# A change to a kernel

A Trainium2 kernel in Tile. Each change is traced through the code before it is run; then its result is given, and at the end why.

## The inputs

From the reference program:

~~~python
D_MODEL = 1024
BATCH = 1
SEQ = 256
DEPTH = 2
DEC_BATCH = 1
DEC_SEQ = 2048
PAST_LEN = 512
GRID_W = 64
N_MIXERS = 2
N_CONV_LAYERS = (DEPTH + 1) // 2
N_NA_LAYERS = DEPTH // 2
CONV_WIDTH = D_MODEL
CONV_K = 31
N_HEADS = 16
HEAD_DIM = D_MODEL // N_HEADS
NA_WIDTH = N_HEADS * HEAD_DIM
NA_ROW_WIN = 8
NA_COL_WIN = 16
Q_BLOCK = 128
EPS = 1e-6
NEG_INF = -1e30
kernel_name = 'hybrid_conv_natten_prefix_dit_step'
_drawn_inputs = setup_inputs
def setup_inputs(seed: int = 0) -> dict:
    key = jax.random.key(seed)
    ks = jax.random.split(key, 20)
    f32 = jnp.float32
    nrm = lambda k, shape, s: jax.random.normal(k, shape, f32) * s
    return {
        'x_prompt': nrm(ks[0], (BATCH, SEQ, D_MODEL), 1.0),
        'x_sample': nrm(ks[1], (DEC_BATCH, DEC_SEQ, D_MODEL), 1.0),
        'c': nrm(ks[2], (DEC_BATCH, D_MODEL), 1.0),
        'cache_k': nrm(ks[3], (DEC_BATCH, N_NA_LAYERS, PAST_LEN, N_HEADS, HEAD_DIM), 1.0),
        'cache_v': nrm(ks[4], (DEC_BATCH, N_NA_LAYERS, PAST_LEN, N_HEADS, HEAD_DIM), 1.0),
        'c_ctx': nrm(ks[5], (D_MODEL,), 1.0),
        'norm_g': 1.0 + nrm(ks[6], (DEPTH, D_MODEL), 0.02),
        'ada_w': nrm(ks[7], (DEPTH, D_MODEL, 3 * D_MODEL), 0.5 * D_MODEL ** -0.5),
        'ada_b': nrm(ks[8], (DEPTH, 3 * D_MODEL), 0.02),
        'conv_w_in': nrm(ks[9], (N_CONV_LAYERS, D_MODEL, 3 * CONV_WIDTH), D_MODEL ** -0.5),
        'conv_dw_w': nrm(ks[10], (N_CONV_LAYERS, CONV_K, CONV_WIDTH), CONV_K ** -0.5),
        'conv_dw_b': nrm(ks[11], (N_CONV_LAYERS, CONV_WIDTH), 0.02),
        'conv_ln_g': 1.0 + nrm(ks[12], (N_CONV_LAYERS, CONV_WIDTH), 0.02),
        'conv_ln_b': nrm(ks[13], (N_CONV_LAYERS, CONV_WIDTH), 0.02),
        'conv_w_out': nrm(ks[14], (N_CONV_LAYERS, CONV_WIDTH, D_MODEL), CONV_WIDTH ** -0.5),
        'na_w_in': nrm(ks[15], (N_NA_LAYERS, D_MODEL, 4 * NA_WIDTH), D_MODEL ** -0.5),
        'na_rpb': nrm(ks[16], (N_NA_LAYERS, N_HEADS, 2 * NA_ROW_WIN - 1, 2 * NA_COL_WIN - 1), 0.1),
        'na_w_out': nrm(ks[17], (N_NA_LAYERS, NA_WIDTH, D_MODEL), NA_WIDTH ** -0.5),
        'final_g': 1.0 + nrm(ks[18], (D_MODEL,), 0.02),
    }
def setup_inputs(seed=0):
    import zlib
    import numpy as np
    out = dict(_drawn_inputs(seed))
    spreads = {}
    factors = {'cache_k': 5.229,
     'cache_v': 4.376,
     'norm_g': 2.965,
     'conv_dw_b': 8.0,
     'conv_ln_g': 8.0,
     'conv_ln_b': 8.0,
     'na_rpb': 64.0,
     'final_g': 8.202}
    for name, (base, spread) in spreads.items():
        noise = np.random.default_rng([zlib.crc32(name.encode()), seed]).standard_normal(out[name].shape)
        drawn = base * np.exp(spread * noise) if base else spread * noise
        out[name] = __import__('jax').numpy.asarray(drawn.astype(out[name].dtype))
    for name, factor in factors.items():
        out[name] = (out[name] * factor).astype(out[name].dtype)
    return out
~~~

## The kernel

This version passes the check below. Parts that the changes do not touch are left out, as marked.

~~~python
from contextlib import ExitStack
import numpy as np
import concourse.bass as bass
import concourse.tile as tile
from concourse import mybir
from concourse._compat import with_exitstack
from concourse.masks import make_identity
F32 = mybir.dt.float32
F32R = mybir.dt.float32r
BF16 = mybir.dt.bfloat16
AF = mybir.ActivationFunctionType
ALU = mybir.AluOpType
AX = mybir.AxisListType
P = 128
D = 1024
NK = D // P
NPR = 256
NSA = 2048
NTOK = NPR + NSA
TAPS = 31
HALF = TAPS // 2
GAP = NPR + HALF
VCOLS = GAP + NSA
EPS = 1e-6
NH = 16
DH = 64
GW = 64
KR = 8
KC = 16
# ... lines 30 to 32 left out
BIAS_ROWS = 15
BIAS_COLS = 48
RPB_PAD = 160
KEY_ROWS = [(0, 11), (4, 15), (12, 15), (20, 12)]
JFIRST = [0, 1, 3, 4]
JKIND = [0, 1, 1, 2]
JBIAS = [16, 8, 8, 0]
GKIND = [0, 1, 1, 2]
class Kern:
    def __init__(self, ctx, tc, io):
        self.tc, self.nc, self.io = tc, tc.nc, io
        self.ctx = ctx
        self.cp = ctx.enter_context(tc.tile_pool(name="consts", bufs=1))
        self.dr = ctx.enter_context(tc.tile_pool(name="scratch", bufs=1, space=bass.MemoryType.DRAM))
        d = lambda name, shape: self.dr.tile(shape, F32, name=name, tag=name)
        self.zc_d = d("zc_d", [D, NTOK])
        self.vc_d = d("vc_d", [D, VCOLS])
        self.x1_d = d("x1_d", [NTOK, D])
# ... lines 51 to 57 stand in the diff
        self.gate_d = d("gate_d", [2, 2, D])
        self.rpb_d = d("rpb_d", [NH, P, BIAS_ROWS, BIAS_COLS])
    def round_pool(self, out, src):
        self.nc.gpsimd.tensor_scalar(out=out, in0=src, scalar1=1.0, scalar2=1.0, op0=ALU.mult, op1=ALU.mult)
    def rest_pool(self, lo, src, hi):
        self.nc.gpsimd.tensor_tensor(out=lo, in0=src, in1=hi.bitcast(F32), op=ALU.subtract)
    def rest_dve(self, lo, src, hi):
        self.nc.vector.tensor_tensor(out=lo, in0=src, in1=hi.bitcast(F32), op=ALU.subtract)
    def t4(self, dt, name, shape=None):
        return self.sp.tile(shape or [P, NK, P], dt, tag="t4", name=name)
    def st(self, dt, name, shape):
        return self.sp.tile(shape, dt, tag="st", name=name)
    def slot(self, dt, name, shape):
        return self.sp.tile(shape, dt, tag="slot", name=name)
    def mm_bank(self, name, tag="mm"):
        return self.ps.tile([P, 512], F32, tag=tag, name=name)
    def tok_rows(self, src, t0, n):
        return (self.io["x_prompt"] if src == "p" else self.io["x_sample"])[0, t0 : t0 + n, :]
    def col(self, src, t0):
        return t0 if src == "p" else NPR + t0
    def constants(self):
        nc, cp, io = self.nc, self.cp, self.io
# ... lines 80 to 82 left out
        nc.vector.memset(self.ones, 1.0 / D)
# ... lines 84 to 86 left out
        rows = self.st(F32, "vrows", [NK * len(names), P])
        for i, (nm, r) in enumerate(names):
            v = io[nm] if nm == "c_ctx" else io[nm][r]
            nc.sync.dma_start(rows[NK * i : NK * i + NK, :], v.rearrange("(k p) -> k p", p=P))
        nc.scalar.activation(rows[0 : 2 * NK, :], rows[0 : 2 * NK, :], AF.Silu)
        pt = self.mm_bank("vec_ps")
        nr = NK * len(names)
        nc.tensor.transpose(pt[:, :nr], rows, self.ident[:nr, :nr])
        self.vecs = cp.tile([P, len(names), NK], F32, tag="vecs", name="vecs")
        nc.vector.tensor_copy(self.vecs.rearrange("p a k -> p (a k)"), pt[:, :nr])
        self.cs = cp.tile([P, NK, 2], F32, tag="cs", name="cs")
        nc.vector.tensor_copy(self.cs, self.vecs[:, 0:2, :].rearrange("p g k -> p k g"))
        self.norm_g = [self.vecs[:, 2, :], self.vecs[:, 3, :]]
        self.dw_b, self.ln_g, self.ln_b = (self.vecs[:, i, :] for i in (4, 5, 6))
        wrow = self.slot(F32, "dw_rows", [TAPS, D])
        nc.sync.dma_start(wrow, io["conv_dw_w"][0])
        self.dw = cp.tile([P, NK, TAPS], F32, tag="dw", name="dw")
        pt = self.mm_bank("dw_ps")
        for k in range(NK):
            nc.tensor.transpose(pt[:, TAPS * k : TAPS * k + TAPS], wrow[:, k * P : k * P + P], self.ident[:TAPS, :TAPS])
        nc.vector.tensor_copy(self.dw.rearrange("p k t -> p (k t)"), pt[:, : NK * TAPS])
# ... lines 108 to 110 left out
    def ada_bias(self, i):
        b = self.slot(F32, f"adab{i}", [2, 3 * D])
        self.nc.sync.dma_start(b, self.io["ada_b"][i].unsqueeze(0).broadcast_to([2, 3 * D]))
        return b
    def ada_chunk(self, i, c, b):
        nc = self.nc
        w = self.slot(F32, f"adaw{i}_{c}", [P, NK, 512])
        nc.sync.dma_start(w, self.io["ada_w"][i][:, c * 512 : c * 512 + 512].rearrange("(k p) n -> p k n", p=P))
        pm = self.mm_bank(f"ada_ps{i}_{c}")
        for k in range(NK):
            nc.tensor.matmul(pm[:2, :], self.cs[:, k, :], w[:, k, :], start=k == 0, stop=k == NK - 1)
        m = self.st(F32, f"adam{i}_{c}", [2, 512])
        nc.vector.tensor_tensor(out=m, in0=pm[:2, :], in1=b[:, c * 512 : c * 512 + 512], op=ALU.add)
        return m
    def ada_cols(self, i, b):
        nc = self.nc
        for c in range(4):
            m = self.ada_chunk(i, c, b)
            pt = self.mm_bank(f"adat_ps{i}_{c}", "tr")
# ... lines 130 to 144 left out
    def spread_row(self, tile, row):
        self.nc.sync.dma_start(tile, row.unsqueeze(0).broadcast_to([P, D]))
        return tile
# ... lines 148 to 159 left out
    def modulated(self, xts, layer, g, hi, lo, c0, name, rest):
        nc = self.nc
        n = P * len(xts)
        for k in range(NK):
            pt = self.mm_bank(f"{name}_t{k}", "tr")
# ... lines 165 to 170 left out
    def hblock(self, layer, src, t0, n):
        name = f"h{layer}_{src}{t0}"
        if n == 512:
            hi, lo = (self.slot(F32R, f"{name}_{s}", [P, NK, n]) for s in ("hi", "lo"))
        else:
# ... lines 176 to 179 left out
            hi, lo = both[:, 0], both[:, 1]
# ... lines 181 to 193 left out
    def weight(self, w, c0, name):
        nc = self.nc
        raw = self.t4(F32, name + "_w")
        nc.sync.dma_start(raw, w[:, c0 : c0 + P].rearrange("(k p) n -> p k n", p=P))
        hi, lo = self.t4(F32R, name + "_wh"), self.t4(F32R, name + "_wl")
# ... lines 199 to 202 left out
    def project(self, out, w, h):
        wh, wl = w
        hh, hl = h
# ... lines 206 to 209 left out
    def conv_in(self, chunk, blocks, during=()):
        nc, io = self.nc, self.io
# ... lines 212 to 226 left out
        for ct in range(NK):
# ... lines 228 to 241 left out
            for part in (1, 0, 2):
                prefetch()
                w = ready.pop(0)
                for src, t0, n, hi, lo in blocks:
                    pm = self.mm_bank(f"ci_ps{chunk}_{ct}_{part}_{src}{t0}")
                    self.project(pm[:, :n], w, (hi, lo))
                    dst = u[:, pos[src, t0] : pos[src, t0] + n]
# ... lines 249 to 273 left out
    def conv_ops(self, chunk, ct, u, c0, c1, v0):
        nc = self.nc
        n = c1 - c0
        nm = f"cv{chunk}_{ct}_{c0}"
        state = {}
        def side():
            acc = self.up.tile([P, n], F32, tag="side", name=nm + "_p", bufs=4)
# ... lines 281 to 297 left out
            v = self.up.tile([P, n], F32, tag="side", name=nm + "_v", bufs=4)
# ... lines 299 to 302 left out
    def conv_norm(self, src, t0, early=False):
        nc = self.nc
        nm = f"ln_{src}{t0}"
        if early:
            work = lambda t: self.t4(F32, nm + t)
            bank = lambda t: self.mm_bank(nm + t, "tr")
        else:
            work = lambda t: self.xp.tile([P, NK, P], F32, tag="ln", name=nm + t, bufs=4)
            bank = lambda t: self.pc.tile([P, 512], F32, tag="ln", name=nm + t, bufs=2)
# ... lines 312 to 322 left out
        pm = bank("_mu")[:, :P]
# ... lines 324 to 327 left out
        pv = bank("_var")[:, :2]
# ... lines 329 to 342 left out
        self.round_pool(yh, v)
        self.rest_pool(yl, v, yh)
        return yh, yl
    def out_weight(self, w, name):
        nc = self.nc
        hi = [self.slot(F32R, f"{name}_h{i}", [P, NK // 2, D]) for i in range(2)]
        lo = [self.slot(F32R, f"{name}_l{i}", [P, NK // 2, D]) for i in range(2)]
        for k in range(NK):
            raw = self.t4(F32, f"{name}_raw{k}", [P, D])
            nc.sync.dma_start(raw, w[k * P : k * P + P, :])
            i, q = divmod(k, NK // 2)
            nc.scalar.copy(hi[i][:, q, :], raw)
            self.rest_pool(lo[i][:, q, :], raw, hi[i][:, q, :])
        return [hi[k // 4][:, k % 4, :] for k in range(NK)], [lo[k // 4][:, k % 4, :] for k in range(NK)]
    def conv_out(self, w, blocks, prepare, ready):
# ... lines 358 to 360 left out
        todo = [(src, t0 + s) for src, t0, n in blocks for s in range(0, n, P)][len(ready) :]
        def prefetch():
            if todo:
                ready.append(self.conv_norm(*todo.pop(0)))
        while len(ready) < 2:
            prefetch()
        for src, t0, n in blocks:
            if prepare:
                b = self.hblock(1, src, t0, n)
                res.append(b)
            g = 0 if src == "p" else 1
            for s in range(0, n, 256):
                xts = []
                for u in range(2):
# ... lines 375 to 377 left out
                    xt = self.t4(F32, f"x1_{src}{a}", [P, D])
                    nc.sync.dma_start(xt, self.tok_rows(src, a, P))
                    for h in range(2):
                        cs = slice(h * 512, h * 512 + 512)
                        pm = self.mm_bank(f"co_{src}{a}_{h}")
                        for k in range(NK):
                            nc.tensor.matmul(pm, yh[:, k, :], wh[k][:, cs], start=k == 0, stop=False)
                            nc.tensor.matmul(pm, yh[:, k, :], wl[k][:, cs], start=False, stop=False)
                            nc.tensor.matmul(pm, yl[:, k, :], wh[k][:, cs], start=False, stop=k == NK - 1)
                        o = self.st(F32, f"co_o{src}{a}_{h}", [P, 512])
                        with self.tc.high_priority():
                            nc.vector.tensor_tensor(out=o, in0=pm, in1=self.gate[g][:, cs], op=ALU.mult)
                        nc.vector.tensor_tensor(out=xt[:, cs], in0=xt[:, cs], in1=o, op=ALU.add)
                    c = self.col(src, a)
                    nc.sync.dma_start(self.x1_d[c : c + P, :], xt)
                    if prepare:
                        xts.append(self.unit_rms(xt, f"n1_{src}{a}"))
                if prepare:
                    self.modulated(xts, 1, g, b[3], b[4], s, f"m1_{src}{t0 + s}", self.rest_dve)
        return res
    def layer1_block(self, src, t0, n):
        nc = self.nc
        b = self.hblock(1, src, t0, n)
        for s in range(0, n, 256):
            xts = []
            for u in range(2):
                a = t0 + s + u * P
                xt = self.xp.tile([P, D], F32, tag="ln", name=f"x1r_{src}{a}", bufs=4)
                c = self.col(src, a)
                nc.sync.dma_start(xt, self.x1_d[c : c + P, :])
                xts.append(self.unit_rms(xt, f"n1_{src}{a}"))
            self.modulated(xts, 1, 0 if src == "p" else 1, b[3], b[4], s, f"m1_{src}{t0 + s}", self.rest_dve)
        return b
    def spread_bias(self):
        src = self.io["rpb_pad"]
        nr, ncl = 2 * KR - 1, 2 * KC - 1
        for qr in range(8):
            for qc in range(16):
# ... lines 416 to 424 stand in the diff
                nm = f"wv{c}_{q}_{blocks[0][:2]}"
                raw = self.t4(F32, nm + "_raw", [P, NK // 2, 256])
                r0 = q * (D // 2)
                c0 = 2 * D + c * 256
                nc.sync.dma_start(raw, w_in[r0 : r0 + D // 2, c0 : c0 + 256].rearrange("(k p) n -> p k n", p=P))
                hi, lo = (self.t4(F32R, f"{nm}_{t}", [P, NK // 2, 256]) for t in ("h", "l"))
                with self.tc.high_priority():
                    nc.scalar.copy(hi, raw)
                    self.rest_pool(lo, raw, hi)
                wh += [hi[:, k, :] for k in range(NK // 2)]
                wl += [lo[:, k, :] for k in range(NK // 2)]
            for src, t0, n, hi, lo in blocks:
                for s in range(0, n, P):
                    pm = self.mm_bank(f"v_ps{c}_{src}{t0 + s}")[:, :256]
                    for k in range(NK):
                        h = hi[:, k, s : s + P]
# ... lines 441 to 457 stand in the diff
                    self.project(pm, w, (hi, lo))
                    a = self.col(src, t0)
                    if part == 1:
                        self.keys(ct, src, t0, n, pm, nm)
                        continue
                    f = self.st(F32, nm + "_f", [P, n])
                    if part == 3:
                        with self.tc.high_priority():
                            nc.scalar.activation(f, pm, AF.Silu)
                        nc.sync.dma_start(self.zn_d[rows, a : a + n], f)
                        continue
                    fo, po = f, pm
                    if src == "s":
                        fo = f.rearrange("p (j r c) -> p r j c", j=4, c=16)
                        po = pm.rearrange("p (r j c) -> p r j c", j=4, c=16)
                    with self.tc.high_priority():
                        nc.scalar.activation(fo, po, AF.Copy, scale=DH ** -0.5)
                    fh, fl = (self.st(F32R, f"{nm}_{s}", [P, n]) for s in ("h", "l"))
                    self.round_pool(fh, f)
# ... lines 477 to 482 stand in the diff
        if src == "p" or n == 512:
            nc.sync.dma_start(dst[rows, a : a + n], f)
            return
        g0 = self.col(src, t0 // 512 * 512)
        r0 = t0 % 512 // GW
        nr = n // GW
        d = dst[rows, g0 : g0 + 512].rearrange("p (j r c) -> p j (r c)", j=4, c=16)[:, :, r0 * 16 : (r0 + nr) * 16]
        nc.sync.dma_start(d, f.rearrange("p (j x) -> p j x", j=4))
    def keys(self, ct, src, t0, n, pm, nm):
        nc = self.nc
        kh, kl = (self.st(F32R, f"{nm}_{s}", [P, n]) for s in ("h", "l"))
        if src == "p":
            f = self.st(F32, nm + "_f", [P, n])
            nc.scalar.copy(f, pm)
            self.round_pool(kh, f)
            self.rest_pool(kl, f, kh)
            pt = self.mm_bank(nm + "_t", "tr")
            for u in range(n // P):
                nc.tensor.transpose(pt[:, u * P : u * P + P], f[:, u * P : u * P + P], self.ident)
            o = self.st(F32, nm + "_o", [P, n])
            nc.vector.tensor_copy(o, pt[:, :n])
            nk = self.io["new_cache_k"][0, 0].rearrange("(u t) h d -> t u (h d)", t=P)
            nc.sync.dma_start(nk[:, :, ct * P : ct * P + P], o.rearrange("p (u c) -> p u c", c=P))
        else:
            nc.scalar.copy(kh, pm)
            self.rest_dve(kl, pm, kh)
        a = self.col(src, t0)
        self.store_keys(self.ks_d, ct, a, n, kh, kl)
    def store_keys(self, dst, ct, a, n, kh, kl):
        for i in range(2):
            h = 2 * ct + i
            sl = slice(i * DH, i * DH + DH)
            self.nc.sync.dma_start(dst[h, i, :, a : a + n], kh[sl, :].bitcast(F32))
            self.nc.sync.dma_start(dst[h, 1 - i, :, a : a + n], kl[sl, :].bitcast(F32))
    def context_keys(self):
        nc, io = self.nc, self.io
        src = io["cache_k"][0, 0].rearrange("(u t) h d -> u t (h d)", t=P)
        rows = []
        for u in range(NCTX // P):
            t = self.t4(F32, f"ck{u}", [P, D])
            nc.sync.dma_start(t, src[u])
            rows.append(t)
        for ct in range(NK):
            pt = self.mm_bank(f"ck_t{ct}", "tr")
            for u, t in enumerate(rows):
                nc.tensor.transpose(pt[:, u * P : u * P + P], t[:, ct * P : ct * P + P], self.ident)
            kh, kl = (self.st(F32R, f"ck_{s}{ct}", [P, NCTX]) for s in ("h", "l"))
            nc.scalar.copy(kh, pt)
            self.rest_dve(kl, pt, kh)
            self.store_keys(self.kc_d, ct, 0, NCTX, kh, kl)
    def phase1(self):
        tc = self.tc
        with ExitStack() as c:
            self.sp = Tagged(c.enter_context(tc.tile_pool(name="sp", bufs=1)), {"slot": 7, "t4": 10, "st": 7})
            self.sm = c.enter_context(tc.tile_pool(name="sm", bufs=3))
            self.ps = c.enter_context(tc.tile_pool(name="ps", bufs=2, space=bass.MemoryType.PSUM))
            with tc.tile_pool(name="convp", bufs=2) as self.up, tc.tile_pool(name="acc", bufs=2, space=bass.MemoryType.PSUM) as self.pc:
# ... lines 540 to 544 left out
                self.gate = [self.spread_row(self.t4(F32, f"gate0_{g}", [P, D]), self.gate_d[0, g]) for g in range(2)]
                B = []
                self.conv_in(0, A, {ct: lambda t=t: B.append(self.layer0_block("s", t, 512)) for ct, t in ((4, 1024),)})
                with tc.high_priority():
                    B.append(self.layer0_block("s", 1536, 512))
                ready = []
                self.conv_in(1, B, {7: lambda: ready.extend(self.conv_norm("p", t, True) for t in (0, P))})
            with tc.tile_pool(name="extra", bufs=1) as self.xp, tc.tile_pool(name="lnps", bufs=1, space=bass.MemoryType.PSUM) as self.pc:
                b = self.ada_bias(1)
                self.ada_cols(1, b)
                self.ada_gate(1, b)
                self.spread_bias()
                self.context_keys()
                w = self.out_weight(self.io["conv_w_out"][0], "co")
                h = self.conv_out(w, [("p", 0, 256), ("s", 0, 512), ("s", 512, 256)], True, ready)
# ... lines 560 to 592 stand in the diff
        nc, T = self.nc, self.T
        self.ck, self.cv = [], []
        for h in range(8 * hg, 8 * hg + 8):
            k = T("ck", [P, NCTX], F32R, f"ck{h}")
            nc.sync.dma_start(k.bitcast(F32), self.kc_d[h].rearrange("s d t -> (s d) t"))
            self.ck.append(k)
        src = self.io["cache_v"][0, 0].rearrange("(u t) h d -> u t (h d)", t=P)
# ... lines 600 to 622 stand in the diff
        nc.sync.dma_start(x, (self.x2_d if hg else self.x1_d)[rows, :])
        wh, wl = w
        yh, yl = y
        for h in range(2):
            cs = slice(h * 512, h * 512 + 512)
            pm = self.bank("mm", f"{nm}_{h}", 1)
            for k in range(4):
                a, b = yh(k)[:, c0 : c0 + P], yl(k)[:, c0 : c0 + P]
                nc.tensor.matmul(pm, a, wh[:, k, cs], start=k == 0, stop=False)
                nc.tensor.matmul(pm, a, wl[:, k, cs], start=False, stop=False)
# ... lines 633 to 640 stand in the diff
        r = self.rms_scale(x, nm)
        nc.vector.scalar_tensor_tensor(out=x, in0=x, scalar=r, in1=fg, op0=ALU.mult, op1=ALU.mult)
        nc.sync.dma_start(dst, x)
    def queries(self, h, a, n, nm):
        nc, T = self.nc, self.T
        q = T("qh", [P, n], F32R, nm + "_qh")
        src = self.qh_d[h * DH : h * DH + DH, a : a + n]
        for i in range(2):
            nc.sync.dma_start(q[i * DH : i * DH + DH, :].bitcast(F32), src)
        return q
    def scores(self, out, q, ql, k, odd):
        half = slice(DH, P) if odd else slice(0, DH)
        self.nc.tensor.matmul(out, q, k, start=True, stop=False)
        self.nc.tensor.matmul(out, ql[half], k[half], start=False, stop=True)
    def head_out(self, o, of, odd, n, nm):
        nc = self.nc
        own, other = (slice(DH, P), slice(0, DH)) if odd else (slice(0, DH), slice(DH, P))
        t = self.T("st", [P, n], F32, nm + "_t")
        nc.scalar.copy(t[own], o[other, :n])
        nc.vector.tensor_tensor(out=of[own], in0=o[own, :n], in1=t[own], op=ALU.add)
    def prompt_attention(self, hg):
        nc, T = self.nc, self.T
        ys = []
        for pr in range(4):
            ct = 4 * hg + pr
# ... lines 666 to 680 stand in the diff
                S = self.bank("S", nm + "_S", 2, 1024)
                for u in range(2):
                    cs = slice(u * P, u * P + P)
                    self.scores(S[:, u * NPR : u * NPR + NPR], q[:, cs], ql[:, cs], k, b)
                m = self.sm.tile([P, 4], F32, tag="m", name=nm + "_m")
                nc.vector.tensor_reduce(out=m[:, 0:2], in_=S[:, :512].rearrange("p (u k) -> p u k", u=2), axis=AX.X, op=ALU.max, negate=True)
                p = T("p", [P, 2, NPR], F32, nm + "_p")
                for u in range(2):
                    nc.scalar.activation(p[:, u], S[:, u * NPR : u * NPR + NPR], AF.Exp, bias=m[:, u : u + 1], accum_out=m[:, 2 + u : 3 + u])
                nc.vector.reciprocal(m[:, 2:4], m[:, 2:4])
                t = self.bank("T", nm + "_T", 2)
                for u in range(2):
                    nc.gpsimd.tensor_scalar(out=p[:, u], in0=p[:, u], scalar1=m[:, 2 + u : 3 + u], scalar2=1.0, op0=ALU.mult, op1=ALU.mult)
                    for kc in range(2):
                        nc.tensor.transpose(t[:, (2 * kc + u) * P : (2 * kc + u + 1) * P], p[:, u, kc * P : kc * P + P], self.ident)
                pt = T("pt", [P, 2, 2, NPR], F32R, nm + "_pt")
                flat = pt.rearrange("p s k q -> p s (k q)")
                nc.scalar.copy(flat[:, 0], t)
                self.rest_dve(flat[:, 1], t, flat[:, 0])
                o = self.bank("O", nm + "_O", 1)
                for s in range(2):
                    for kc in range(2):
                        nc.tensor.matmul(o[:, :NPR], v[:, kc].rearrange("p s d -> p (s d)"), pt[:, s, kc], start=s + kc == 0, stop=s + kc == 2)
                self.head_out(o, of, b, NPR, nm)
            sz = T("st", [P, NPR], F32, f"pa{ct}_z")
            nc.sync.dma_start(sz, self.zn_d[rows, 0:NPR])
            nc.vector.tensor_tensor(out=of, in0=of, in1=sz, op=ALU.mult)
            if pr % 2 == 0:
                ys.append(tuple(T("y", [P, 2, NPR], F32R, f"pa{ct}_y{t}") for t in ("h", "l")))
            yh, yl = ys[-1]
# ... lines 711 to 725 stand in the diff
            rows = slice(ct * P, ct * P + P)
            ql = T("ql", [P, 512], F32R, f"sa{G}_{ct}_ql")
            nc.sync.dma_start(ql.bitcast(F32), self.ql_d[rows, a0 : a0 + 512])
            of = T("st", [P, 2, 2, P], F32, f"sa{G}_{ct}_of")
# ... lines 730 to 764 stand in the diff
            zv = sz.rearrange("p (r j c) -> p j r c", j=4, c=16)
            for j in range(4):
                ov = of[:, j // 2, 1 - j % 2].rearrange("p (r c) -> p r c", c=16)
                nc.vector.tensor_tensor(out=zv[:, j], in0=ov, in1=zv[:, j], op=ALU.mult)
            if pr % 2 == 0:
                ys.append(tuple(T("y", [P, 2, 512], F32R, f"sa{G}_{ct}_y{t}") for t in ("h", "l")))
            yh, yl = ys[-1]
            self.round_pool(yh[:, pr % 2], sz)
            self.rest_pool(yl[:, pr % 2], sz, yh[:, pr % 2])
        return (lambda k: ys[k // 2][0][:, k % 2]), (lambda k: ys[k // 2][1][:, k % 2])
    def unit(self, h, b, j, q, ql, kv, bm, nl, R, pt, jj, nm):
        nc, T = self.nc, self.T
        cs = slice(j * P, j * P + P)
        S = self.bank("S", nm + "_S", 2, 1024)
        loc = S[:, 512 : 512 + nl]
        kw = kv[:, :, 8 * JFIRST[j] : 8 * JFIRST[j] + 32].rearrange("p r (a c) -> p a r c", c=8)
        self.scores(S[:, :512], q[:, cs], ql[:, cs], self.ck[h % 8], b)
        self.scores(loc, q[:, cs], ql[:, cs], kw, b)
        m = self.sm.tile([P, 4], F32, tag="m", name=nm + "_m")
        nc.vector.tensor_reduce(out=m[:, 0:1], in_=S[:, :512], axis=AX.X, op=ALU.max)
        nc.vector.tensor_tensor_reduce(loc, loc, bm[:, :nl], 1.0, m[:, 0:1], ALU.add, ALU.max, accum_out=m[:, 1:2])
        nc.vector.tensor_scalar(out=m[:, 2:3], in0=m[:, 1:2], scalar1=-1.0, scalar2=None, op0=ALU.mult)
        p = T("p", [P, 1024], F32, nm + "_p")
        n = 512 + nl
        nc.scalar.activation(p[:, :n], S[:, :n], AF.Exp, bias=m[:, 2:3], accum_out=m[:, 3:4])
        nc.vector.reciprocal(m[:, 3:4], m[:, 3:4])
        nc.gpsimd.tensor_scalar(out=p[:, :n], in0=p[:, :n], scalar1=m[:, 3:4], scalar2=1.0, op0=ALU.mult, op1=ALU.mult)
        for part, w in ((0, P), (1, 8 * R)):
            t = self.bank("T", f"{nm}_T{part}", 2)
            for c in range(4):
                a = 512 * part + c * w
                nc.tensor.transpose(t[:w, c * P : c * P + P], p[:, a : a + w], self.ident)
            at = 1 - jj if part == 0 else jj
            tv = t[:w].rearrange("p (c q) -> p c q", c=4)
            nc.scalar.copy(pt[:w, 0, part, :, at], tv)
            self.rest_dve(pt[:w, 1, part, :, at], tv, pt[:w, 0, part, :, at])
    def values(self, h, b, pair, pt, v, R, o):
        nc = self.nc
        o = o[:, pair * 256 : pair * 256 + 256]
        c0 = JFIRST[2 * pair]
        w = 8 * R
        hh = h % 8
# ... lines 807 to 813 stand in the diff
                dst = o[:, P:] if c == 0 else o[:, :P] if c == 4 else o
                nc.tensor.matmul(dst, v[:w, c0 + c].rearrange("p s d -> p (s d)"), loc[:, lo:hi], start=False, stop=s == 1 and c == 3)
class Tagged:
    def __init__(self, pool, bufs):
        self.pool, self.bufs = pool, bufs
    def tile(self, shape, dt, tag, name):
        return self.pool.tile(shape, dt, tag=tag, name=name, bufs=self.bufs[tag])
def neighbourhood_masks():
    out = np.zeros((3, P, 3, 480), np.float32)
    q = np.arange(P)
    for gk, G in enumerate((0, 1, 3)):
        r0, R = KEY_ROWS[G]
        rs = np.clip(8 * G + q // 16 - KR // 2, 0, NSA // GW - KR)
        row = r0 + np.arange(R)
        ok_r = (row >= rs[:, None]) & (row < rs[:, None] + KR)
        for jk, j in enumerate((0, 1, 3)):
            cs = np.clip(16 * j + q % 16 - KC // 2, 0, GW - KC)
            col = 8 * JFIRST[j] + np.arange(32)
            ok_c = (col >= cs[:, None]) & (col < cs[:, None] + KC)
            ok = ok_c.reshape(P, 4, 1, 8) & ok_r.reshape(P, 1, R, 1)
            out[gk, :, jk, : 32 * R] = np.where(ok, 0.0, NEG).reshape(P, -1)
    return out
def layout(inputs):
    pad = np.zeros(RPB_PAD, np.float32)
    return {
        "rpb_pad": np.concatenate([pad, np.asarray(inputs["na_rpb"]).reshape(-1), pad]),
        "nb_mask": neighbourhood_masks(),
# ... lines 841 to 843 left out
_OUTS = [("y_prompt", (1, NPR, D)), ("y_sample", (1, NSA, D)), ("new_cache_k", (1, 1, NPR, NH, DH)), ("new_cache_v", (1, 1, NPR, NH, DH))]
@with_exitstack
def step_kernel(ctx, tc, io):
    k = Kern(ctx, tc, io)
    k.phase1()
    k.phase2()
def kernel(**inputs):
    import concourse.bacc as bacc
    from concourse.bass_utils import run_bass_kernel_spmd
# ... lines 853 to 855 left out
    io = {n[3:]: nc.dram_tensor(n, a.shape, mybir.dt.from_np(a.dtype), kind="ExternalInput").ap() for n, a in arrays.items()}
    for n, shape in _OUTS:
        io[n] = nc.dram_tensor(f"out_{n}", shape, F32, kind="ExternalOutput").ap()
    with tile.TileContext(nc, schedule_with_timeline_sim=True) as tc:
        step_kernel(tc, io)
    r = run_bass_kernel_spmd(nc, [arrays], core_ids=[0])
    return tuple(r.results[0][f"out_{n}"] for n, _ in _OUTS)
~~~

## The check

Each version is built for the chip and then run in the instruction-level simulator with its race detector on. The run must end, and the outputs must be finite and agree with the reference within bounds. A version can fail by a data race, a semaphore race, a deadlock, NaN or inf, wrong values, a read of memory that it has not written, or a refusal by the build. The simulator fills memory that was never written with NaN and refuses most reads of bytes that still belong to an earlier tile. Tile gives a tile its slot at its first write; tiles of one tag take their slots in the order in which the code first writes them, while other ready work may be reordered; a deadlock over slots is found when the kernel is built.

## Change 1, to the kernel above

~~~diff
--- before.py
+++ after.py
@@ -51,7 +51,9 @@
         self.qh_d = d("qh_d", [D, NTOK])
         self.ql_d = d("ql_d", [D, NTOK])
         self.ks_d = d("ks_d", [NH, 2, DH, NTOK])
-        self.v_d = d("v_d", [NTOK, D])
+        self.vp_d = d("vp_d", [NPR, NH, 2, DH])
+        self.vs_d = d("vs_d", [8, NSA // GW, 8, NH, 2, DH])
+        self.bm_d = d("bm_d", [NH, 3, P, 3, 480])
         self.zn_d = d("zn_d", [D, NTOK])
         self.kc_d = d("kc_d", [NH, 2, DH, NCTX])
         self.x2_d = d("x2_d", [NTOK, D])
@@ -416,9 +418,10 @@
                 off = RPB_PAD + (KR - 1 - 4 - qr) * ncl + KC - 1 - 16 - qc
                 ap = bass.AP(src.tensor, src.offset + off, [[nr * ncl, NH], [ncl, BIAS_ROWS], [1, BIAS_COLS]])
                 self.nc.sync.dma_start(self.rpb_d[:, qr * 16 + qc], ap)
-    def na_in(self, blocks):
+    def na_in(self, blocks, side=()):
         nc, io = self.nc, self.io
         w_in = io["na_w_in"][0]
+        side = iter(side)
         for c in range(D // 256):
             wh, wl = [], []
             for q in range(2):
@@ -441,17 +444,14 @@
                         nc.tensor.matmul(pm, h, wh[k], start=k == 0, stop=False)
                         nc.tensor.matmul(pm, h, wl[k], start=False, stop=False)
                         nc.tensor.matmul(pm, lo[:, k, s : s + P], wh[k], start=False, stop=k == NK - 1)
-                    v = self.st(F32, f"v{c}_{src}{t0 + s}", [P, 256])
-                    nc.scalar.copy(v, pm)
-                    a = self.col(src, t0 + s)
-                    nc.sync.dma_start(self.v_d[a : a + P, c * 256 : c * 256 + 256], v)
-                    if src == "p":
-                        nv = io["new_cache_v"][0, 0].rearrange("t h d -> t (h d)")
-                        nc.sync.dma_start(nv[t0 + s : t0 + s + P, c * 256 : c * 256 + 256], v)
+                    self.store_values(c, src, t0 + s, pm)
+                next(side, None)
         for ct in range(NK):
             rows = slice(ct * P, ct * P + P)
             for part in (1, 0, 3):
                 w = self.weight(w_in, part * D + ct * P, f"ni{blocks[0][:2]}_{ct}_{part}")
+                next(side, None)
+                next(side, None)
                 for src, t0, n, hi, lo in blocks:
                     nm = f"ni_{ct}_{part}_{src}{t0}"
                     pm = self.mm_bank(nm)[:, :n]
@@ -477,6 +477,48 @@
                     self.rest_pool(fl, f, fh)
                     self.store_q(self.qh_d, rows, src, t0, n, fh.bitcast(F32))
                     self.store_q(self.ql_d, rows, src, t0, n, fl.bitcast(F32))
+    def store_values(self, c, src, t0, pm):
+        nc = self.nc
+        nm = f"v{c}_{src}{t0}"
+        vt = self.st(F32R, nm, [P, 4, 2, DH])
+        pv = pm.rearrange("p (h d) -> p h d", d=DH)
+        hs = slice(4 * c, 4 * c + 4)
+        if src == "p":
+            v = self.st(F32, nm + "_f", [P, 4, DH])
+            with self.tc.high_priority():
+                nc.scalar.copy(v, pv)
+            nc.sync.dma_start(self.io["new_cache_v"][0, 0, t0 : t0 + P, hs, :], v)
+            self.round_pool(vt[:, :, 0], v)
+            self.rest_pool(vt[:, :, 1], v, vt[:, :, 0])
+            nc.sync.dma_start(self.vp_d[t0 : t0 + P, hs], vt.bitcast(F32))
+            return
+        with self.tc.high_priority():
+            nc.scalar.copy(vt[:, :, 0], pv)
+            self.rest_dve(vt[:, :, 1], pv, vt[:, :, 0])
+        for i in range(P // GW):
+            sl = slice(i * GW, i * GW + GW)
+            nc.sync.dma_start(self.vs_d[:, t0 // GW + i, :, hs], vt[sl].bitcast(F32))
+    def masked_bias(self):
+        nc = self.nc
+        work = lambda shape, name: self.xp.tile(shape, F32, tag="ln", name=name, bufs=4)
+        for gk, G in enumerate((0, 1, 3)):
+            r0, R = KEY_ROWS[G]
+            b0 = r0 - 8 * G + 4
+            view = lambda ap: ap[:, : 32 * R].rearrange("p (a r c) -> p a r c", a=4, c=8)
+            masks = []
+            for i in range(2):
+                m = work([P, 2 - i, 480], f"mask{gk}_{i}")
+                nc.sync.dma_start(m, self.io["nb_mask"][gk][:, (0, 2)[i] : (2, 3)[i], :])
+                masks += [m[:, u] for u in range(2 - i)]
+            for h in range(NH):
+                raw = work([P, BIAS_ROWS, BIAS_COLS], f"rb{gk}_{h}")
+                nc.sync.dma_start(raw, self.rpb_d[h])
+                for i, cb in enumerate((16, 8, 0)):
+                    t = self.st(F32, f"bm{gk}_{h}_{i}", [P, 480])
+                    bv = raw[:, b0 : b0 + R, cb : cb + 32].rearrange("p r (a c) -> p a r c", c=8)
+                    nc.vector.tensor_tensor(out=view(t), in0=bv, in1=view(masks[i]), op=ALU.add)
+                    nc.sync.dma_start(self.bm_d[h, gk, :, i, : 32 * R], t[:, : 32 * R])
+                yield
     def store_q(self, dst, rows, src, t0, n, f):
         nc = self.nc
         a = self.col(src, t0)
@@ -560,33 +602,39 @@
                 rest = [("s", 768, 256), ("s", 1024, 512), ("s", 1536, 512)]
                 self.conv_out(w, rest, False, [])
                 self.na_in(h)
-                self.na_in([self.layer1_block(*b) for b in rest])
+                h = [self.layer1_block(*b) for b in rest]
+                self.na_in(h, self.masked_bias())
     def phase2(self):
         tc, nc, io = self.tc, self.nc, self.io
         with ExitStack() as c:
-            bufs = {"w2": 2, "ck": 8, "cv": 4, "vl": 3, "vraw": 1, "kt": 2, "qh": 3, "ql": 2, "bias": 1, "bm": 3, "mask": 1,
-                    "p": 2, "pt": 2, "st": 6, "y": 6, "x": 2, "row": 2}
+            bufs = {"w2": 2, "ck": 8, "cv": 4, "vl": 3, "kt": 2, "qh": 3, "ql": 2, "bm": 2,
+                    "p": 3, "pt": 2, "st": 6, "y": 6, "x": 3, "row": 1}
             self.sp = Tagged(c.enter_context(tc.tile_pool(name="ap", bufs=1)), bufs)
             self.sm = c.enter_context(tc.tile_pool(name="asm", bufs=4))
             self.ps = c.enter_context(tc.tile_pool(name="aps", bufs=1, space=bass.MemoryType.PSUM))
             T = lambda tag, shape, dt, name: self.sp.tile(shape, dt, tag=tag, name=name)
             self.T = T
-            gate = self.spread_row(T("row", [P, D], F32, "gate1_s"), self.gate_d[1, 1])
             fg = self.spread_row(T("row", [P, D], F32, "final_g"), io["final_g"])
+            side = iter(())
             for hg in range(2):
                 self.context(hg)
-                w = self.out_rows(hg)
-                y = self.prompt_attention(hg)
-                gp = self.spread_row(T("x", [P, D], F32, f"gate1_p{hg}"), self.gate_d[1, 0])
-                for u in range(NPR // P):
-                    dst = io["y_prompt"][0, u * P : u * P + P, :]
-                    self.out_tile(hg, w, y, u * P, gp, fg, slice(u * P, u * P + P), dst, f"p{u}")
-                for G in range(4):
-                    y = self.sample_attention(hg, G)
-                    for u in range(4):
-                        a = G * 512 + u * P
-                        dst = io["y_sample"][0, a : a + P, :]
-                        self.out_tile(hg, w, y, u * P, gate, fg, slice(NPR + a, NPR + a + P), dst, f"s{G}{u}")
+                for G in (None, 0, 1, 2, 3):
+                    if G is None or G == 0:
+                        for _ in side:
+                            pass
+                        w = self.out_rows(hg, 0 if G is None else 1)
+                    y = self.prompt_attention(hg) if G is None else self.sample_attention(hg, G, side)
+                    for _ in side:
+                        pass
+                    side = self.out_group(hg, G, w, y, fg)
+            for _ in side:
+                pass
+    def out_group(self, hg, G, w, y, fg):
+        out = self.io["y_prompt" if G is None else "y_sample"][0]
+        base, t0, n = (0, 0, NPR) if G is None else (NPR, G * 512, 512)
+        for u in range(0, n, P):
+            a = t0 + u
+            yield from self.out_tile(hg, w, y, u, fg, slice(base + a, base + a + P), out[a : a + P, :], f"{G}_{u}")
     def bank(self, tag, name, bufs, n=512):
         return self.ps.tile([P, n], F32, tag=tag, name=name, bufs=bufs)
     def context(self, hg):
@@ -600,23 +648,24 @@
         for u in range(NCTX // P):
             raw = T("st", [P, 8 * DH], F32, f"cvr{hg}_{u}")
             nc.sync.dma_start(raw, src[u][:, hg * 512 : hg * 512 + 512])
-            v = T("cv", [P, 4, 2, 2, DH], F32R, f"cv{hg}_{u}")
-            r = raw.rearrange("p (a b d) -> p a b d", b=2, d=DH)
-            for b in range(2):
-                self.round_pool(v[:, :, b, b], r[:, :, b])
-                self.rest_pool(v[:, :, b, 1 - b], r[:, :, b], v[:, :, b, b])
+            v = T("cv", [P, 8, 2, DH], F32R, f"cv{hg}_{u}")
+            r = raw.rearrange("p (h d) -> p h d", d=DH)
+            self.round_pool(v[:, :, 0], r)
+            self.rest_pool(v[:, :, 1], r, v[:, :, 0])
             self.cv.append(v)
-    def out_rows(self, hg):
+    def out_rows(self, hg, g):
         nc, T = self.nc, self.T
-        hi, lo = (T("w2", [P, 4, D], F32R, f"w2{t}{hg}") for t in ("h", "l"))
+        hi, lo = (T("w2", [P, 4, D], F32R, f"w2{t}{hg}{g}") for t in ("h", "l"))
+        gate = self.spread_row(T("x", [P, D], F32, f"gate1_{g}{hg}"), self.gate_d[1, g])
         for k in range(4):
-            raw = T("x", [P, D], F32, f"w2r{hg}_{k}")
+            raw = T("x", [P, D], F32, f"w2r{hg}{g}_{k}")
             r0 = (4 * hg + k) * P
             nc.sync.dma_start(raw, self.io["na_w_out"][0, r0 : r0 + P, :])
+            nc.gpsimd.tensor_tensor(out=raw, in0=raw, in1=gate, op=ALU.mult)
             nc.scalar.copy(hi[:, k, :], raw)
             self.rest_pool(lo[:, k, :], raw, hi[:, k, :])
         return hi, lo
-    def out_tile(self, hg, w, y, c0, gate, fg, rows, dst, nm):
+    def out_tile(self, hg, w, y, c0, fg, rows, dst, nm):
         nc, T = self.nc, self.T
         nm = f"o{hg}_{nm}"
         x = T("x", [P, D], F32, nm + "_x")
@@ -633,8 +682,9 @@
                 nc.tensor.matmul(pm, b, wh[:, k, cs], start=False, stop=k == 3)
             o = T("st", [P, 512], F32, f"{nm}_o{h}")
             with self.tc.high_priority():
-                nc.vector.tensor_tensor(out=o, in0=pm, in1=gate[:, cs], op=ALU.mult)
+                nc.scalar.copy(o, pm)
             nc.gpsimd.tensor_tensor(out=x[:, cs], in0=x[:, cs], in1=o, op=ALU.add)
+            yield
         if hg == 0:
             nc.sync.dma_start(self.x2_d[rows, :], x)
             return
@@ -666,15 +716,12 @@
             rows = slice(ct * P, ct * P + P)
             ql = T("ql", [P, NPR], F32R, f"pa{ct}_ql")
             nc.sync.dma_start(ql.bitcast(F32), self.ql_d[rows, 0:NPR])
-            raw = T("vraw", [P, 2, 2, DH], F32, f"pa{ct}_v")
-            nc.sync.dma_start(raw, self.v_d[0:NPR, rows].rearrange("(u t) (b d) -> t u b d", t=P, d=DH))
             of = T("st", [P, NPR], F32, f"pa{ct}_of")
             for b in range(2):
                 h = 2 * ct + b
                 nm = f"pa{h}"
                 v = T("vl", [P, 2, 2, DH], F32R, nm + "_v")
-                self.round_pool(v[:, :, b], raw[:, :, b])
-                self.rest_pool(v[:, :, 1 - b], raw[:, :, b], v[:, :, b])
+                nc.sync.dma_start(v.bitcast(F32), self.vp_d[:, h].rearrange("(u t) s d -> t u s d", t=P))
                 k = T("kt", [P, NPR], F32R, nm + "_k")
                 nc.sync.dma_start(k.bitcast(F32), self.ks_d[h][:, :, 0:NPR].rearrange("s d t -> (s d) t"))
                 q = self.queries(h, 0, NPR, nm)
@@ -711,15 +758,11 @@
             self.round_pool(yh[:, pr % 2], of)
             self.rest_pool(yl[:, pr % 2], of, yh[:, pr % 2])
         return (lambda k: ys[k // 2][0][:, k % 2]), (lambda k: ys[k // 2][1][:, k % 2])
-    def sample_attention(self, hg, G):
+    def sample_attention(self, hg, G, side):
         nc, T = self.nc, self.T
         r0, R = KEY_ROWS[G]
         a0 = NPR + G * 512
         nl = 4 * R * 8
-        mask = T("mask", [P, 3, 480], F32, f"mask{hg}{G}")
-        nc.sync.dma_start(mask, self.io["nb_mask"][GKIND[G]])
-        kind = lambda ap: ap[:, :nl].rearrange("p (a r c) -> p a r c", a=4, c=8)
-        brow = r0 - 8 * G + 4
         ys = []
         for pr in range(4):
             ct = 4 * hg + pr
@@ -730,35 +773,25 @@
             for b in range(2):
                 h = 2 * ct + b
                 nm = f"sa{G}_{h}"
-                raw = T("vraw", [P, 8, DH], F32, nm + "_vr")
-                src = self.v_d[NPR + r0 * GW : NPR + (r0 + R) * GW, h * DH : h * DH + DH]
-                src = src.rearrange("(r a c) d -> a r c d", a=8, c=8)
-                for a in range(8):
-                    nc.sync.dma_start(raw[: 8 * R, a, :], src[a])
                 v = T("vl", [P, 8, 2, DH], F32R, nm + "_v")
-                vr = raw[: 8 * R]
-                self.round_pool(v[: 8 * R, :, b], vr)
-                self.rest_pool(v[: 8 * R, :, 1 - b], vr, v[: 8 * R, :, b])
+                src = self.vs_d[:, r0 : r0 + R, :, h].rearrange("a r c s d -> (r c) a (s d)")
+                nc.sync.dma_start(v[: 8 * R].rearrange("p a s d -> p a (s d)").bitcast(F32), src)
                 k = T("kt", [P, R * GW], F32R, nm + "_k")
                 ka = NPR + r0 * GW
                 nc.sync.dma_start(k.bitcast(F32), self.ks_d[h][:, :, ka : ka + R * GW].rearrange("s d t -> (s d) t"))
                 kv = k.rearrange("p (r c) -> p r c", c=GW)
                 q = self.queries(h, a0, 512, nm)
-                bias = T("bias", [P, BIAS_ROWS, BIAS_COLS], F32, nm + "_b")
-                nc.sync.dma_start(bias, self.rpb_d[h])
-                bms = []
-                for i, cb in enumerate((16, 8, 0)):
-                    bm = T("bm", [P, 480], F32, f"{nm}_bm{i}")
-                    bv = bias[:, brow : brow + R, cb : cb + 32].rearrange("p r (a c) -> p a r c", c=8)
-                    nc.gpsimd.tensor_tensor(out=kind(bm), in0=bv, in1=kind(mask[:, i]), op=ALU.add)
-                    bms.append(bm)
+                bm = T("bm", [P, 3, 480], F32, nm + "_bm")
+                nc.sync.dma_start(bm[:, :, :nl], self.bm_d[h, GKIND[G]][:, :, :nl])
                 o = self.bank("O", nm + "_O", 1)
                 for pair in range(2):
                     pt = T("pt", [P, 2, 2, 4, 2, P], F32R, f"{nm}_{pair}_pt")
                     for jj in range(2):
                         j = 2 * pair + jj
-                        self.unit(h, b, j, q, ql, kv, bms[JKIND[j]], nl, R, pt, jj, f"{nm}_{j}")
+                        self.unit(h, b, j, q, ql, kv, bm[:, JKIND[j]], nl, R, pt, jj, f"{nm}_{j}")
                     self.values(h, b, pair, pt, v, R, o)
+                    if pair == 1:
+                        next(side, None)
                 self.head_out(o, of.rearrange("p a b q -> p (a b q)"), b, 512, nm)
             sz = T("st", [P, 512], F32, f"sa{G}_{ct}_z")
             nc.sync.dma_start(sz, self.zn_d[rows, a0 : a0 + 512])
@@ -807,7 +840,7 @@
         for s in range(2):
             for c in range(4):
                 x = pt[:, s, 0, c].rearrange("p a q -> p (a q)")
-                nc.tensor.matmul(o, self.cv[c][:, hh // 2, b].rearrange("p s d -> p (s d)"), x, start=s + c == 0, stop=False)
+                nc.tensor.matmul(o, self.cv[c][:, hh].rearrange("p s d -> p (s d)"), x, start=s + c == 0, stop=False)
             loc = pt[:w, s, 1].rearrange("p c a q -> p (c a q)")
             for c in (0, 4, 1, 2, 3):
                 lo, hi = max(256 * c - P, 0), min(256 * c + P, 1024)
~~~

### Trace

1. Hunks in order.
- Scratch: `v_d` becomes `vp_d`, `vs_d`, `bm_d`.
- `na_in`: takes a `side` generator and calls `store_values`.
- `store_values` and `masked_bias`: new, on tags `st` and `ln`.
- `phase2`: new buffer counts; output tiles become generators drained inside the next attention.
- `context`: `cv` becomes `[P, 8, 2, DH]`.
- `out_rows`: folds the gate into the weights.
- `out_tile`: yields twice, and ScalarE copies `pm`.
- Both attentions load split values, and the sample attention a ready bias; `values` indexes `cv[c][:, hh]`.

2. Are all names rewired? The printed uses of `v_d` are gone: prompt reads `vp_d`, sample reads `vs_d`. `row` has one buffer and only `fg` remains on it. `vraw`, `bias` and `mask` have no caller left. Prompt values are written by `vp_d[t0 : t0 + P, hs]`, t0 = 0 and 128, c = 0..3, so heads 0..15 are all covered. The read `self.vp_d[:, h].rearrange("(u t) s d -> t u s d", t=P)` has the shape `[128, 2, 2, 64]` of `v`. Consistent.

3. Sample values: does the token mapping hold? `vt` has token partitions; token 64·i + 8a + c goes to `vs_d[a, t0//64 + i, c]`. First trip t0 = 0 gives rows 0 and 1, a middle one t0 = 1024 gives rows 16 and 17, the last t0 = 1920 gives rows 30 and 31 of 32. The source is `[64, 4, 2, 64]`, the destination `[8, 8, 4, 2, 64]`: 32768 elements each, and the last three destination dims are one run of 512, leaving 8 × 8 × 512. Ranks differ, but the removed load `raw[: 8 * R, a, :], src[a]` already paired `[8R, 64]` with `[R, 8, 64]`, so the builder takes such a pair. The load groups `(r c)`: r steps 8·2048 and c steps 2048, so it merges; the shape is `[8R, 8, 128]`, partition r·8 + c as in the old load. `values` reads only `v[:w]`, w = 8R, so unwritten partitions stay unread.

4. Does hi/lo order matter? Formerly odd heads put hi in the second half. `head_out` computes `o[own] + o[other]`, a symmetric sum, and both `cv` and `vl` now use hi first. Context and local therefore accumulate matching halves, and the sum is unchanged.

5. Engine legality in `store_values`. ScalarE copies PSUM to an F32R SBUF slice; VectorE takes one PSUM input, `pv`, and one SBUF input, within the Trainium skill's limit of one PSUM tensor input. GpSimd works on `v` and `vt`, both SBUF, for the prompt only. The ScalarE and VectorE reads of one PSUM bank are ordered, because `rest_dve` reads the hi part that ScalarE writes. In `out_tile`, `nc.scalar.copy(o, pm)` leaves GpSimd with SBUF operands only. In `masked_bias` both SBUF inputs start at partition 0, so the quadrant hazard does not arise; the three free dims are those the removed GpSimd add used.

6. Bias content. Kinds: G = 0 gives b0 = 0 − 0 + 4 = 4, R = 11, rows 4..14 of 15. G = 1 gives 4 − 8 + 4 = 0, R = 15. G = 3 gives 20 − 24 + 4 = 0, R = 12. G = 2 gives 12 − 16 + 4 = 0, R = 15, equal to G = 1, and `GKIND` maps both to 1. Masks: tile 0 holds kinds 0 and 1, tile 1 holds kind 2; offsets (16, 8, 0) match the removed loop. Written columns are `: 32 * R`, read columns `:nl` = 32R, so nothing unwritten is read for widths 352, 480, 384.

7. Does the generator finish? It yields 3 × 16 = 48 times. `na_in` calls `next` per c and block, 4 × 3 = 12, then 24 × 2 = 48: 60 calls. All 48 bodies run, and the writes of `bm_d` precede phase 2 in program order on a tracked tile.

8. `ln` slots: four. Two masks are held through 16 heads while raws turn over in the other two. Would fixed rotation deadlock here? Tile allocates from a free pool. At the next kind, the first new mask takes a raw's slot, and the old masks are free after head 15. Largest tile is 3840 bytes, within the 4096-byte slot of `conv_norm`. `st` tiles of 1920 or 2048 bytes fit too.

9. Phase 2 space: removed 2048 + 2880 + 5760 + 4096 = 14784 bytes; added 5760 (`bm`) + 4096 (`p`) + 4096 (`x`) = 13952. It shrinks.

10. `out_rows` slots. Each call follows `for _ in side: pass`, so old `w2` readers precede. `gate` holds one `x` slot, raws use two. Folding is right: the gate scales output columns, and `raw` has output channels on its free axis. Prompt uses `gate_d[1, 0]`, sample `gate_d[1, 1]`.

11. `y` slots: six, four per group. During G = 1, the old four stay live until the last half of group 0's output. New pair pr = 0 fills six. Pair pr = 2 is first written after heads 4 and 5, when six of eight halves have been emitted; its write needs slots freed by halves 7 and 8, which come later in code. Is that a cycle? Those halves sit in heads 6 and 7. They need `w2`, old `y`, `x`, bank `mm` and an `st` tile. Heads 6 and 7 need `ql`, `kt`, `qh`, `vl`, `bm`, `p`, `pt`, `S`, `T`, `O`; none reads the blocked pair.

12. Same tag order for `st`: while the pair is blocked, `sz` of pr = 2 is held, plus later `of`, `t`, `o`, and a second `sz`: at most five of six. The blocked write is on tag `y` only, so other ready work passes it. Half 8 releases all four old tiles, which supplies pr = 2. No cycle; the write merely waits.

13. The `context(1)` call precedes the drain of group 3. It needs old `ck` and `cv`, whose readers are all already emitted; its `st` raws depend on nothing in the pending generator. Closed. Eight `next` calls meet eight yields, and the tail is drained after attention. The rms lines are partly left out but keep their place after both halves.

14. Weighing: no fault was found. The riskiest new access is the `y` write at pr = 2, whose slots are released by later code; `next(side, None)` in heads 6 and 7, independent of that write, closes it. Second is the five-dim `vs_d` store. The forecast is a pass, with a slot deadlock as the main residual risk.

Verdict before the run: it passes the check (chance of passing: 81 in 100).

### Result

The version passed the check.

## Why change 1 passed

A near version produced NaN or inf:

~~~text
NonfiniteError: bm_d_68 has 147456 nan elements, 100%
~~~

From that version to this one (the hunks that bear on the fault; 4 others are left out):

~~~diff
--- before.py
+++ after.py
@@ -452,4 +452,5 @@
                 w = self.weight(w_in, part * D + ct * P, f"ni{blocks[0][:2]}_{ct}_{part}")
                 next(side, None)
+                next(side, None)
                 for src, t0, n, hi, lo in blocks:
                     nm = f"ni_{ct}_{part}_{src}{t0}"
~~~

The easiest place to break was the generator `masked_bias`, whose bodies run only when `next(side, None)` is called. It yields 3 × 16 = 48 times. `na_in` calls it 4 × 3 = 12 times in the value loop, plus 24 weights × 2 = 48, so 60 calls cover all 48 bodies.

The second `next(side, None)` beside `w = self.weight(...)` keeps this right. Without it, as in the near version, there are 12 + 24 = 36 calls. These run kind 0 (16 heads), kind 1 (16) and only heads 0 to 3 of kind 2. Heads 4 to 15 of kind 2 in `bm_d` are then never written, yet `self.bm_d[h, GKIND[G]][:, :, :nl]` reads them at G = 3. With R = 12, nl is 384 and one such read has 128 × 3 × 384 = 147456 elements, exactly the message's count, all NaN. Kind 0 would give 135168 and kind 1 184320. The first head affected is likely head 4; the message names none.

The deciding rule comes from the code (a suspended generator body does not run) and the check's statement that unwritten memory holds NaN. The other edits bring no counted shortage: the eight `next` calls of each sample attention at G = 1 to 3 meet the eight yields of the group before it, and `for _ in side` drains the tail, as well as the prompt's group and group 3 whole.

On a chip. No chip run of this version is shown, and a pass in the simulator leaves that open.

The trace in hindsight. The forecast was right. Step 7 decided it, counting 48 yields against 12 + 48 = 60 calls; the near run confirms that this count is critical, since 36 calls fail. Step 12's "at most five of six" is not proved: it counts one `t` and one `o`, while heads 6 and 7 with halves 7 and 8 write two of each. Step 14 ranked the `y` write at pr = 2 above the generator count that the near run shows to be fragile. The pass settles, for the build and simulator, the `y` and `st` slot doubt, the `ln` turnover in step 8 and the mismatched-rank store in step 3. Step 13 noted that the rms lines are partly left out; the verdict did not rest on them.

To carry over. When work that fills a buffer is moved into a generator stepped from another loop without a final drain, count the `next` calls against the yields, and compare the shortfall with the slices read later.
